# A change to a kernel

A Trainium2 kernel in Tile. Each change is traced through the code before it is run; then its result is given, and at the end why.

## The inputs

From the reference program:

~~~python
D_MODEL = 2048
BATCH = 1
SEQ = 512
DEPTH = 1
CHUNK = 64
HEAD_DIM = 128
N_HEADS_SB = 8
N_HEADS_FOX = 8
W_SB = N_HEADS_SB * HEAD_DIM
W_FOX = N_HEADS_FOX * HEAD_DIM
MIX_WIDTH = W_SB + W_FOX
IN_COLS = 3 * W_SB + 3 * W_FOX + N_HEADS_FOX
D_FF = 4 * D_MODEL
Q_BLOCK = 128
EPS = 1e-6
kernel_name = "hybrid_stickbreaking_fox_block"
_drawn_inputs = setup_inputs
def setup_inputs(seed: int = 0) -> dict:
    key = jax.random.key(seed)
    ks = jax.random.split(key, 12)
    f32 = jnp.float32
    x = jax.random.normal(ks[0], (BATCH, SEQ, D_MODEL), f32)
    g_attn = 1.0 + 0.05 * jax.random.normal(ks[1], (DEPTH, D_MODEL), f32)
    w_in = jax.random.normal(ks[2], (DEPTH, D_MODEL, IN_COLS), f32) * D_MODEL ** -0.5
    b_f = jax.random.uniform(ks[3], (DEPTH, N_HEADS_FOX), f32, 1.0, 4.0)
    g_out_sb = 1.0 + 0.05 * jax.random.normal(ks[4], (DEPTH, W_SB), f32)
    g_out_fox = 1.0 + 0.05 * jax.random.normal(ks[5], (DEPTH, W_FOX), f32)
    w_out = jax.random.normal(ks[6], (DEPTH, MIX_WIDTH, D_MODEL), f32) * MIX_WIDTH ** -0.5
    g_mlp = 1.0 + 0.05 * jax.random.normal(ks[7], (DEPTH, D_MODEL), f32)
    w_up = jax.random.normal(ks[8], (DEPTH, D_MODEL, D_FF), f32) * D_MODEL ** -0.5
    w_down = jax.random.normal(ks[9], (DEPTH, D_FF, D_MODEL), f32) * D_FF ** -0.5
    g_final = 1.0 + 0.05 * jax.random.normal(ks[10], (D_MODEL,), f32)
    return {"x": x, "g_attn": g_attn, "w_in": w_in, "b_f": b_f,
            "g_out_sb": g_out_sb, "g_out_fox": g_out_fox, "w_out": w_out,
            "g_mlp": g_mlp, "w_up": w_up, "w_down": w_down, "g_final": g_final}
def setup_inputs(seed=0):
    import zlib
    import numpy as np
    out = dict(_drawn_inputs(seed))
    spreads = {}
    factors = {}
    for name, (base, spread) in spreads.items():
        noise = np.random.default_rng([zlib.crc32(name.encode()), seed]).standard_normal(out[name].shape)
        drawn = base * np.exp(spread * noise) if base else spread * noise
        out[name] = __import__('jax').numpy.asarray(drawn.astype(out[name].dtype))
    for name, factor in factors.items():
        out[name] = (out[name] * factor).astype(out[name].dtype)
    return out
~~~

## The kernel

This version passes the check below. Parts that the changes do not touch are left out, as marked.

~~~python
from contextlib import ExitStack
import concourse.bass as bass
import concourse.tile as tile
from concourse import mybir
from concourse._compat import with_exitstack
from concourse.masks import make_identity
F32 = mybir.dt.float32
F32R = mybir.dt.float32r
AF = mybir.ActivationFunctionType
ALU = mybir.AluOpType
PSUM = bass.MemoryType.PSUM
P = 128
NT = 512
TB = NT // P
D = 2048
KC = D // P
NH = 8
# ... lines 18 to 28 left out
def block_kernel(ctx, tc, x, g_attn, w_in, b_f, g_out_sb, g_out_fox, w_out, g_mlp, w_up, w_down, g_final, y):
# ... lines 30 to 34 left out
    cp = ctx.enter_context(tc.tile_pool(name="const", bufs=1))
# ... lines 36 to 42 left out
    def split(hi, lo, src, scale=None):
        if scale is None:
            ins = act.copy(hi, src)
            lows[0] = dve.tensor_tensor(lo, src, hi.bitcast(F32), op=ALU.subtract)
        else:
            ins = act.mul(hi, src, scale)
            lows[0] = dve.scalar_tensor_tensor(lo, src, scale, hi.bitcast(F32), op0=ALU.mult, op1=ALU.subtract)
        return ins
    more_parts, turn = [], [0]
    def hi_lo(n):
# ... lines 53 to 56 left out
        return [wp.tile([P, 2 * NT], F32R, tag=f"w{c}", name=f"w{c}")[:, :n] for c in "hl"]
    def mm3(out, sh, sl, mh, ml, first, last):
        pe.matmul(out, sh, mh, start=first, stop=False, skip_group_check=True)
        pe.matmul(out, sh, ml, start=False, stop=False, skip_group_check=True)
        return pe.matmul(out, sl, mh, start=False, stop=last, skip_group_check=True)
# ... lines 62 to 75 left out
    def u_tile(c):
        return tuple(up.tile([P, NT], F32R, tag=f"u{p}{c}", name=f"u{p}") for p in "hl")
    ident = cp.tile([P, P], F32, name="ident")
    make_identity(nc, ident)
    g_rows = cp.tile([KC, P], F32, name="g_rows")
    act.dma_start(g_rows, g_attn[0].rearrange("(h p) -> h p", p=P))
    act.preload_act_table_set("natural_log_exp_and_others")
    g_in = cp.tile([P, KC], F32, name="g_in")
    g_rest = cp.tile([P, KC + 2 * NH], F32, name="g_rest")
    g_up, g_sb, g_fx = g_rest[:, :KC], g_rest[:, KC:KC + NH], g_rest[:, KC + NH:]
# ... lines 86 to 99 left out
    ROOMS = [f"f{c}{p}" for c in "hl" for p in A_ORDER]
    EARLY = [ROOMS[i] for i in (0, 1, 2, 3, 12, 13, 6, 7)]
    form1 = ctx.enter_context(tc.tile_pool(name="form1", bufs=1, reuse_waits="tile"))
    h4 = [[form1.tile([P, 4, NT], F32R, tag=EARLY[2 * i + j], name=f"h{c}{i}") for j, c in enumerate("HL")] for i in range(KC // 4)]
    hH, hL = ([h4[k // 4][c][:, k % 4, :] for k in range(KC)] for c in range(2))
# ... lines 105 to 107 left out
    K8 = KC // 2
    def v_columns(h):
        return 2 * WSB + h * P if h < NH else o0 + 2 * WSB + (h - NH) * P
    class Plan:
        def __init__(self):
            self.jobs = []
        def at(self, t, f, *args):
            self.jobs.append((t, len(self.jobs), f, args))
        def run(self):
            for _, _, f, args in sorted(self.jobs, key=lambda j: j[:2]):
                f(*args)
    class Piece:
        def __init__(self, src, a, b):
            self.src, self.a, self.b = src, a, b
        def load(self):
            self.raw = wp.tile([P, self.a, self.b], F32, tag="wraw", name="wraw")
            sp.dma_start(self.raw, self.src)
        def source(self):
            return self.raw
        def cast(self):
            self.hi, self.lo = (w.rearrange("p (a b) -> p a b", a=self.a) for w in hi_lo(self.a * self.b))
            act.copy(self.hi, self.source())
        def low(self):
            lows[0] = dve.tensor_tensor(self.lo, self.source(), self.hi.bitcast(F32), op=ALU.subtract)
        def plan(self, plan, load, cast, low):
            plan.at(load, self.load)
            plan.at(cast, self.cast)
            plan.at(low, self.low)
            return self
    def q_piece(i, which, half):
        h = order[i]
        c0 = (o0 if h >= NH else 0) + h % NH * P + which * WSB
        return Piece(w_in[half * K8 * P:(half + 1) * K8 * P, c0:c0 + P].rearrange("(a p) c -> p a c", p=P), K8, P)
    manual = tc.manual_schedule(engines={pe.engine, act.engine, dve.engine, sp.engine})
    manual.__enter__()
    first_piece = q_piece(0, 0, 0)
    with ExitStack() as stage:
        vf = stage.enter_context(tc.tile_pool(name="vf", bufs=1, reuse_waits="tile"))
        vq = [stage.enter_context(tc.tile_pool(name="vq0", bufs=1, side="right", reuse_waits="tile"))]
        vps = [stage.enter_context(tc.tile_pool(name=f"v{c}", bufs=1, space=PSUM, reuse_waits="tile")) for c in "xyz"]
        trp = stage.enter_context(tc.tile_pool(name="tr0", bufs=2, space=PSUM, reuse_waits="tile"))
        HALVES = slice(0, 4), slice(4, 8)
        x1 = vf.tile([P, 2, K8, 2 * P], F32, tag="e0", name="x1")
        x11, x21 = x1[:, 0], x1[:, 1]
        x12, f5 = (vf.tile([P, K8, 2 * P], F32, tag=f"e{i}", name=name) for i, name in ((1, "x12"), (2, "f5")))
        def bank(c):
            return vps["xyz".index(c)].tile([P, 2, NT], F32, tag=c, name=f"v{c}")
        def vtile(i):
            return vq[min(i, 1)].tile([P, K8, NV], F32, tag=f"q{i}", name=f"q{i}")
        def stored(i):
            return vq[0].tile([P, 2, NV], F32, tag=f"s{i}", name=f"s{i}")
        vrows = w_in.rearrange("(s a p) c -> s p a c", s=2, p=P)
        xr_cm = tc.tile_pool(name="xr", bufs=1, side="right", reuse_waits="tile")
        xr = xr_cm.__enter__()
        xt = [xr.tile([P, 2, TB, NT], F32, name=f"x{c}") for c in "ab"]
        plan = Plan()
        def x_block(k):
            c = k // 4
            return xt[c % 2][:, c // 2]
        def load_x(k, n):
            i = k % 4
            sp.dma_start(x_block(k)[:, :, i * P:(i + n) * P], xq[:, :, k * P:(k + n) * P])
        def columns(out, v, n):
            ps = trp.tile([P, NT], F32, tag="tr", name="trg")
            pe.transpose(ps[:, :n], v, ident[:n, :n])
            dve.tensor_copy(out, ps[:, :n])
        turned = {}
        def turn_x(k):
            ps = turned[k] = trp.tile([P, NT], F32, tag="tr", name="tr")
            for t in range(TB):
                pe.transpose(ps[:, t * P:(t + 1) * P], x_block(k)[:, t, k % 4 * P:(k % 4 + 1) * P], ident)
        def x_high(k):
            act.mul(hH[k], turned[k], g_in[:, k:k + 1])
        def x_low(k):
            dve.scalar_tensor_tensor(hL[k], turned[k], g_in[:, k:k + 1], hH[k].bitcast(F32), op0=ALU.mult, op1=ALU.subtract)
        def x_more(k):
            dve.tensor_scalar(x1[:, :, k, :], turned[k].rearrange("p (s n) -> p s n", s=2), g_in[:, k:k + 1], None, op0=ALU.mult)
        def x_right(k):
            act.mul(x12[:, k - K8, :], turned[k][:, :2 * P], g_in[:, k:k + 1])
        def x_sum(k):
            dve.scalar_tensor_tensor(f5[:, k - K8, :], turned[k][:, 2 * P:], g_in[:, k:k + 1], x21[:, k - K8, :], op0=ALU.mult, op1=ALU.add)
        def square_x(half, t):
            x_ = xt[half][:, :, t, :]
            act.activation(x_, x_, AF.Square, accum_out=ss1[:, t, half:half + 1])
        Y, Z = bank("y"), bank("z")
        first_ps = [Y[:, 0], Y[:, 1], Z[:, 0], Z[:, 1]]
# ... lines 194 to 199 stand in the diff
                mm3(first_ps[t][:, :m], hH[j][:, ts], hL[j][:, ts], piece.hi[:, i, :], piece.lo[:, i, :], j == 0, j == KC - 1)
        seq = [j for k in range(K8) for j in (k, k + K8)]
        t0, step = 6.5, 1.93
        mm_at = {j: t0 + step * n for n, j in enumerate(seq)}
        pieces = {}
        for j in (0, K8):
            pieces[j] = Piece(w_rows[0][:, j // K8:j // K8 + 1, c0:c0 + m], 1, m), 0
# ... lines 207 to 213 stand in the diff
            plan.at(-50 + i, f, *args)
# ... lines 215 to 237 stand in the diff
        def load_quadrant(group, name, i):
            t_ = quads[group][name] = vtile(i)
            s, j = int(name[0]) - 1, int(name[1]) - 1
            c0 = v_columns(order[2 if group == 1 else 8]) + j * NV
            for a in range(0, K8, 2):
                sp.dma_start(t_[:, a:a + 2], vrows[s][:, a:a + 2, c0:c0 + NV])
        plan.at(mm_at[5], load_quadrant, 1, "21", 0)
        TV = mm_at[KC - 1] + step - 0.2
        rows_ = xr.tile([KC + 2 * NH, P], F32, name="rows")
        def load_rows():
            i = 0
            for r in (g[0].rearrange("(h p) -> h p", p=P) for g in (g_mlp, g_out_sb, g_out_fox)):
                sp.dma_start(rows_[i:i + r.shape[0], :], r)
                i += r.shape[0]
            sp.dma_start(bf, b_f.to_broadcast([P, NH]))
        def take_rows():
            columns(g_rest, rows_, KC + 2 * NH)
            dve.tensor_scalar(g_rest[:, KC:], g_rest[:, KC:], -0.5 / P, None, op0=ALU.mult)
        plan.at(mm_at[5] + 0.5, load_rows)
        plan.at(TV + 0.6, take_rows)
        def sums_of_x(p, a):
            out, u, v = {7: (x21, x11, x21), 6: (x11, f5, x11)}[p]
            dve.tensor_tensor(out[:, a], u[:, a], v[:, a], op=ALU.subtract)
        plan.at(mm_at[5] + 2.0, sums_of_x, 7, HALVES[0])
        plan.at(mm_at[6] + 2.0, sums_of_x, 6, HALVES[0])
        plan.at(TV + 0.9, sums_of_x, 7, HALVES[1])
        for t in range(TB):
            plan.at(TV - 2.4 + (0, 1.8, 3.6, 5.6)[t], square_x, 1, t)
        S = {}
        first_v = [None]
        def copy_first(i, ps):
            if i == 0:
                first_v[0] = wp.tile([P, TB, 2 * P], F32, tag="wraw", name="v0")
            act.copy(first_v[0][:, 2 * i:2 * i + 2], ps[:, :, :2 * P])
            act.copy(gates[:, 2 * i:2 * i + 2], ps[:, :, 2 * P:m])
            if i == 1:
                sp.dma_start(vd[0], first_v[0])
        plan.at(TV + 4.3, copy_first, 0, Y)
        plan.at(TV + 6.5, copy_first, 1, Z)
        class Product(Piece):
            def __init__(self, p, group, a, T, first):
                self.p, self.a0, self.T, self.group = p, a, T, group
                self.a, self.b, self.first = 2, NV, first
                self.names = {1: ("11",), 2: ("21",), 3: ("22",), 5: ("11", "12", "11"), 6: ("11", "22", "11"),
                              4: ("21", "21", "11"), 7: ("12", "22", "12")}[p]
            def source(self):
                return quads[self.group][self.names[0]][:, self.a0:self.a0 + 2]
            def sum(self):
                out, u, v = (quads[self.group][n][:, self.a0:self.a0 + 4] for n in self.names)
                dve.tensor_tensor(out, u, v, op=ALU.subtract)
            def left(self, k):
                p = self.p
                if p in (1, 2, 4):
                    i, j = {1: (0, 0), 2: (1, 0), 4: (1, 1)}[p]
                    return [h[k + i * K8][:, j * 2 * P:(j + 1) * 2 * P] for h in (hH, hL)]
                return [h[:, k, :] for h in S[p]]
            def multiply(self):
                ps = self.T[0]
                for t in range(2):
                    ts = slice(t * P, (t + 1) * P)
                    for i in range(2):
                        k = self.a0 + i
                        lh, ll = self.left(k)
                        mm3(ps[:, t, :NV], lh[:, ts], ll[:, ts], self.hi[:, i, :], self.lo[:, i, :],
                            self.first and k == 0, k == K8 - 1)
        def new_bank(T, c):
            T[0] = bank(c)
        TP = 8.45
        def product(p, group, T, t, new=None, leads=(6.4, 4.2, 2.6)):
            if new is not None:
                plan.at(t - 0.01, new_bank, T, new)
            for n, a in enumerate(range(0, K8, 2)):
                w = Product(p, group, a, T, new is not None)
                tm = t + TP / 4 * n
                if len(w.names) > 1 and a % 4 == 0:
                    plan.at(tm - leads[0], w.sum)
                if group == 1 and p == 2:
                    plan.at(t + (-3.3, -1.5, 0.3, 2.3)[n], w.cast)
                    plan.at(t + (-1.5, -0.3, 2.2, 4.0)[n], w.low)
                elif group == 1 and p == 1:
                    plan.at(t + (-3.35, -1.25, 0.85, 2.95)[n], w.cast)
                    plan.at(t + (-2.45, -0.15, 1.95, 4.15)[n], w.low)
                else:
                    plan.at(tm - leads[1], w.cast)
                    plan.at(tm - leads[2], w.low)
# ... lines 323 to 326 left out
            f = wp.tile([P, 4, 2 * P], F32, tag="wraw", name="f3")
            dve.tensor_tensor(f, x12[:, a], x11[:, a], op=ALU.subtract)
            f3.append(f)
        def form_tiles(p):
            if p == 3:
                t_ = vf.tile([P, 2, K8, 2 * P], F32R, tag="e0", name="s3")
                S[p] = [t_[:, 0], t_[:, 1]]
            else:
                S[p] = [vf.tile([P, K8, 2 * P], F32R, tag=f"e{i}", name=f"s{p}") for i in PLACES[p]]
        def form_source(p, i):
            return f3[i] if p == 3 else {5: f5, 6: x11, 7: x21}[p][:, HALVES[i]]
# ... lines 338 to 343 left out
        def make_left(p, high, low):
            for i in range(2):
                plan.at(TV + high[i], form_high, p, i)
                plan.at(TV + low[i], form_low, p, i)
# ... lines 348 to 377 left out
            return wp.tile([P, 2, NV], F32, tag="wraw", name="s2")
# ... lines 379 to 430 left out
    with tc.tile_pool(name="att", bufs=1, side="right", reuse_waits="tile") as at, \
# ... lines 432 to 443 left out
        plan = Plan()
# ... lines 445 to 468 left out
        def gates_3():
            cps = now["cps"] = atp.tile([P, TB, 2 * NH], F32, tag="o", name="cps")
            for t in range(TB):
                for i in range(t + 1):
                    pe.matmul(cps[:, t, :], utri if i == t else onesr, lf[:, i, :], start=(t == 0 and i == 0),
                              stop=(i == t), skip_group_check=True)
# ... lines 475 to 485 left out
        def project(i, which, piece, half, k0, k1):
            if half == 0 and k0 == 0:
                ps_of[i, which] = acc.tile([P, NT], F32, tag="acc", name="accq")
            for a in range(k0, k1):
                k = half * K8 + a
                mm3(ps_of[i, which], piece.hi[:, a, :], piece.lo[:, a, :], hH[k], hL[k], k == 0, k == KC - 1)
# ... lines 492 to 501 left out
        def low_u(i, which):
            hi, lo = u_of[i, which]
            dve.tensor_tensor(lo, now["qf"], hi.bitcast(F32), op=ALU.subtract)
        def v_tiles():
            return tuple(at.tile([P, TB, 2 * P], F32R, tag=f"v{c}", name=f"v{c}", bufs=2) for c in "hl")
# ... lines 507 to 530 left out
        class Head:
            def __init__(self, i):
                self.i, self.h = i, order[i]
            def scores(self):
                q, k = u_of[self.i, 0], u_of[self.i, 1]
                s = atp.tile([P, 1536], F32, tag="s", name="s")
                for i in (3, 2, 0, 1):
                    n = (i + 1) * P
                    qs = slice(i * P, (i + 1) * P)
# ... lines 540 to 561 left out
            def plan_fox(self, plan, t):
                h = self.h - NH
                def load():
# ... lines 565 to 584 left out
                for dt, f in ((-4.0, load), (10.85, start), (14.6, maxed), (16.8, soft), (20.1, scale)):
# ... lines 586 to 602 left out
            def product(self):
                v, hs = v_of[self.i // 2], slice(self.i % 2 * P, (self.i % 2 + 1) * P)
# ... lines 605 to 609 left out
                for j in range(TB):
                    n = NT - j * P
                    js = slice(OFF_T[j], OFF_T[j] + n)
# ... lines 613 to 646 left out
        class WeightSums:
            def __init__(self, m, ds, place):
                self.m, self.ds, self.place, self.n = m, ds, place, len(ds) * NT
            def load(self, sides=(0, 1)):
# ... lines 651 to 659 left out
            def low(self, i):
# ... lines 661 to 665 left out
            def high_6(self):
                self.hi = at.tile([P, 2, NT], F32R, tag="thi", name="thi")[:, 0]
                act.copy(self.hi, self.q[3][:, :NT])
            def low_6(self):
                t2 = self.q[3][:, :NT]
                dve.tensor_tensor(t2.bitcast(F32R), t2, self.hi.bitcast(F32), op=ALU.subtract)
                sp.dma_start(whigh[:, self.m // 2, self.m % 2], self.hi.bitcast(F32))
# ... lines 673 to 675 left out
        def whole(m, t):
            w = WeightSums(m, (0, 1), lambda: mixed[:, :NH].rearrange("p (q a) n -> p q (a n)", a=2))
            for dt, f in ((-15.0 if m else 6.5, lambda: w.load((0,))), (2.7 if m else 6.6, lambda: w.load((1,))),
                          (21.5, lambda: w.high(0)), (22.3, lambda: w.low(0)), (TPER + 1.75, lambda: w.high(1)),
                          (TPER + 2.5, lambda: w.low(1)), (TPER + 3.3, lambda: w.sum(0)), (TPER + 6.7, lambda: w.sum(1)), (TPER + 6.8, lambda: w.store(0, 2)),
# ... lines 681 to 683 left out
        def half(m, d, n):
# ... lines 685 to 687 left out
            jobs = [(17.6 if n == 8 else 8.3, w.load)]
            if d == 0:
                c, a = (23.2, (1.75, 2.4, 3.1, 3.8, 5.6, 6.4)) if n > 7 else (16.4, (5.5, 6.3, 7.0, 9.0, 12.0, 17.4))
                jobs += [(c, lambda: w.high(0)), (c + 0.7, lambda: w.low(0)), (c + 1.2, lambda: w.sum(0)), (c + 2.0, lambda: w.sum(1))]
                jobs += [(TPER + dt, f) for dt, f in zip(a, (lambda: w.high(1), lambda: w.low(1), lambda: w.sum(2), lambda: w.sum(3), w.high_6, w.low_6))]
                jobs += [(TPER + a[-1] + 0.1, w.store)]
            else:
                at_ = (23.7, 24.4, 25.1, TPER + 2.4) if n > 8 else [TPER + dt for dt in (2.4, 3.1, 6.4, 7.1)]
                jobs += [(dt, lambda j=j: w.sum(j)) for j, dt in enumerate(at_)] + [(at_[-1] + 0.1, w.store)]
            for dt, f in jobs:
                plan.at(t + dt, f)
        def last_values(pieces, step, t):
            if step == 0 and t == 0:
                banks = [accs[1].tile([P, NT], F32, tag="acc", name="accv") for _ in range(2)]
                now["v"] = [banks[t_ // 2][:, t_ % 2 * 2 * P:(t_ % 2 + 1) * 2 * P] for t_ in range(TB)]
            ts = slice(t * P, (t + 1) * P)
            for i in range(4):
                k = 4 * step + i
                mm3(now["v"][t], hH[k][:, ts], hL[k][:, ts], pieces[step].hi[:, i, :], pieces[step].lo[:, i, :],
                    k == 0 and t % 2 == 0, k == KC - 1)
# ... lines 708 to 716 left out
        for n in range(2 * NH + 1):
            t = TPER * n
            i_s, i_o = n - 1, n - 2
            if n < 2 * NH:
                pieces = []
                for a, (which, hf) in enumerate(((0, 0), (0, 1), (1, 0), (1, 1))):
                    if n + a == 0:
                        pieces.append(first_piece)
                        continue
                    cast, low = ((-11.7, -6.9), (0.3, 5.4), (5.6, 10.9), (12.45, 13.95))[a]
                    if n == 1 and a == 0:
                        cast, low = -7.0, -5.0
                    if n == 0:
                        cast, low = ((0, 0), (0.3, 1.5), (3.0, 5.0), (10.9, 13.0))[a]
                    pieces.append(q_piece(n, which, hf).plan(plan, t + cast - 16, t + cast, t + low))
# ... lines 732 to 734 left out
                for a, k0, k1, dt in marks:
                    plan.at(t + dt, project, n, (0, 0, 1, 1)[a], pieces[a], a % 2, k0, k1)
# ... lines 737 to 740 left out
            else:
                pieces = []
                for a in range(4):
# ... lines 744 to 746 left out
                    cast, low = ((-11.7, -6.9), (0.3, 3.3), (9.0, 10.0), (13.0, 14.5))[a]
                    pieces.append(w.plan(plan, t + cast - 16, t + cast, t + low))
                unit = 0
                for a in range(4):
                    for tt in range(TB):
                        dt = 1.45 * unit + (0 if unit < 2 else 1.95) + (0 if unit < 13 else 1.1)
                        plan.at(t + dt, last_values, pieces, a, tt)
# ... lines 754 to 756 left out
            if 0 <= i_s < 2 * NH:
                H = heads[i_s]
                ts = t + 6.45 if n < 2 * NH else t + 2.95
                plan.at(ts, H.scores)
                (H.plan_sb if H.h < NH else H.plan_fox)(plan, ts - 6.45)
# ... lines 762 to 834 left out
    class Unit:
        def __init__(self, u):
            self.u = u
            cols = slice(2 * u * P, 2 * (u + 1) * P)
# ... lines 839 to 841 left out
            if u >= 2:
                self.load(0)
                self.load(1)
            self.A = None
            self.both = u >= 2
        def load(self, i, a=slice(0, KC // 2)):
            if a.start == 0:
                self.raw = rw.tile([P, KC // 2, 2 * P], F32, tag="rw", name="wu")
# ... lines 850 to 864 left out
        def parts(self, p):
            src = self.source(p)
            hi, lo = self.room(p)
            split(hi, lo, src)
            return hi, lo
        def multiply(self, p, parts):
            hi, lo = parts
# ... lines 872 to 877 left out
            if self.both:
                narrow_first = p in (2, 3, 4)
                for narrow in (narrow_first, not narrow_first):
                    for a in PAIRS:
                        last = a == PAIRS[-1] and narrow != narrow_first
                        if narrow:
                            ins = pe.matmul(ps[:, 2 * P:], lo[:, a, :], f_parts(p, a)[0], start=False, stop=last, skip_group_check=True)
                        else:
                            ins = pe.matmul(ps, hi[:, a, :], f_both(p, a), start=a == PAIRS[0] and p in (1, 5), stop=last, skip_group_check=True)
                return ins
            if p == 2:
                pe.matmul(self.rest, hi[:, 0, :], f_parts(p, PAIRS[0])[0], start=True, stop=True, skip_group_check=True)
            for a in PAIRS:
                ins = mm3(ps, hi[:, a, :], lo[:, a, :], *f_parts(p, a), a == PAIRS[0] and p in (1, 5), a == PAIRS[-1])
# ... lines 892 to 896 left out
        def copies(self, p):
# ... lines 898 to 905 left out
            t1, t2 = slice(0, 2 * P), slice(2 * P, NT)
# ... lines 907 to 913 left out
        def sums(self, p):
            t1, t2 = slice(0, 2 * P), slice(2 * P, NT)
# ... lines 916 to 926 left out
        def finish(self, p):
            if self.both:
                self.copies(p)
                self.sums(p)
                if p == 3:
                    for _ in self.squares():
# ... lines 933 to 939 left out
            t1, t2 = slice(0, 2 * P), slice(2 * P, NT)
# ... lines 941 to 958 left out
    A, B, C = (q.tile([P, 2, NT], F32, name=f"acco{c}") for c, q in zip("abc", (aps, bps, cps)))
# ... lines 960 to 970 left out
    def out_piece(p, db, m0):
        hi, lo = (w.rearrange("p (a b) -> p a b", a=2) for w in hi_lo(2 * NT))
        if db == 0 and p in (1, 2):
            begun_ = [sp.dma_start(w.bitcast(F32), wraws[p - 1][:, m0 // 2, i]) for i, w in enumerate((hi, lo))][1]
        elif db == 0 and p == 6:
            begun_ = sp.dma_start(hi.bitcast(F32), whigh[:, m0 // 2])
            sp.dma_start(lo.bitcast(F32), wsums[:, m0 // 2, 3, db])
        else:
            raw = out_weights(p, db, m0)
            casts[0] = split(hi, lo, raw[0])
            begun_ = raw[1]
        ps = {2: B[db], 5: C, 3: C}.get(p, A[db])
        for t in range(2):
            ts = slice(t * P, (t + 1) * P)
            for i in range(2):
                mm3(ps[:, t, :], G[p][0][:, m0 + i, ts], G[p][1][:, m0 + i, ts], hi[:, i, :], lo[:, i, :],
                    m0 + i == 4 and p in (1, 5, 2), m0 + i == 3)
        return begun_
    def out_weights(p, db, m0):
        raw = wp.tile([P, 2, NT], F32, tag="wraw", name="wo")
        cols = slice(db * NT, (db + 1) * NT)
# ... lines 992 to 998 left out
    first_loads = [(u, k, slice(a, a + 2)) for u in range(2) for k in range(2) for a in range(0, KC // 2, 2)]
    hr, quarter = [[None, None], [None, None]], {}
    def begin(t, j, db):
        if t + j + db == 0:
            quarter[t, j] = wp.tile([P, 2, NT], F32, tag="wraw", name="x2")
# ... lines 1004 to 1006 left out
    def take(p, db):
        q, ps = {1: ((0, 0), A[db]), 5: ((1, 1), C), 6: ((0, 1), A[db]), 2: ((0, 0), B[db]), 7: ((1, 1), A[db]),
                 3: ((0, 1), C), 4: ((1, 0), A[db])}[p]
        for t in range(2) if p == 4 else [slice(0, 2)]:
# ... lines 1011 to 1031 left out
    def left_form(p, db, j):
        if F[p][db] is None:
            F[p][db] = form.tile([P, 4, 2, 2 * P], F32R, tag=f"f{'hl'[db]}{p}", name=f"f{p}")
        a_form(p, hr[db][j], [F[p][db][:, 2 * j:2 * j + 2, c, :] for c in range(2)])
    pending = []
    for db in range(2):
        if db == 1:
            begin(0, 0, db)
        else:
# ... lines 1041 to 1056 left out
            begin(0, 0, db)
# ... lines 1058 to 1061 left out
        for i, p in enumerate(G_ORDER):
            for m0 in (2,) if db == 0 and p in (1, 2) else (4, 6, 0, 2):
# ... lines 1064 to 1067 left out
                if (db or p in (3, 4)) and m0 in (6, 2) and first_loads:
                    with tc.issue_after(ins.ins):
                        u, k, a = first_loads.pop(0)
                        units[u].load(k, a)
                if db == 0 and p in (6, 5, 7) and m0 == 2:
                    with tc.issue_after(ins.ins):
                        begin(*{6: (0, 1), 5: (1, 1), 7: (1, 0)}[p], db)
# ... lines 1075 to 1083 left out
            if db == 1 and p == 2:
                begin(0, 1, db)
                begin(1, 1, db)
            if db == 1 and p == 3:
                begin(1, 0, db)
# ... lines 1089 to 1116 left out
    for u0, n in GROUPS:
        ufd[u0, n] = {p: dp.tile([P, 2, n, 2 * P], F32, name=f"ufd{p}_{u0}") for p in range(1, 8)}
# ... lines 1119 to 1124 left out
        st = wp.tile([P, 2, 2, 2 * P], F32R, tag="wraw", name="st")
# ... lines 1126 to 1136 left out
        st = wp.tile([P, 2, NT], F32R, tag="wraw", name="su")
# ... lines 1138 to 1142 left out
    UF_AT = dict(zip(ORDER, (1, 5, 6, 2, 7, 4, 3)))
    SUM_AT = dict(zip(ORDER[1:], (1, 5, 6, 2, 7, 4)))
# ... lines 1145 to 1162 left out
    def multiply_down(ps, p, u0, hi, lo, first, last):
        m = hi.shape[1]
        for t in range(2):
            ts = slice(t * P, (t + 1) * P)
            for u in range(m):
                mm3(ps[:, t, :], uf[p][:, 0, u0 + u, ts], uf[p][:, 1, u0 + u, ts], hi[:, u, :], lo[:, u, :],
# ... lines 1169 to 1189 left out
    def second(p, b, db, n):
        src = down_source(p, b, 0, n)
        ps = M1[db] if p == 1 else dps.tile([P, 2, NT], F32, tag="dps", name="accd")
        for u0 in range(0, n, 2):
            m = min(2, n - u0)
            hi, lo = down_room(m)
            casts[0] = split(hi, lo, src[:, u0:u0 + m, :])
            multiply_down(ps, p, u0, hi, lo, u0 == 0 and p != 1, u0 + m == n)
# ... lines 1198 to 1201 left out
        r = wp.tile([P, 2, NT], F32, tag="wraw", name="xr")
# ... lines 1203 to 1269 left out
        if w is not None and k not in srcs and k not in rooms:
# ... lines 1271 to 1273 left out
        if w is not None and k not in rooms:
            rooms[k] = w.room(p)
            act.copy(rooms[k][0], srcs[k])
    def step_low(k):
        w, p = at_step(k)
        if w is not None and k in srcs:
            hi, lo = rooms[k]
            lows[0] = dve.tensor_tensor(lo, srcs.pop(k), hi.bitcast(F32), op=ALU.subtract)
# ... lines 1282 to 1340 left out
    def last_weights(n, at_):
# ... lines 1342 to 1344 left out
        for u in range(2):
            t_ = at_[u]([P, 2, 2, NT], f"ws{n}_{u}")
# ... lines 1347 to 1350 left out
    def last_hidden(u, *tiles):
        us[u] = []
        for i in range(2):
            t_ = tiles[i]([P, 2, NT], f"us{u}_{i}")
# ... lines 1355 to 1357 left out
    pieces = [(p, db) for db in range(2) for p in (2, 3, 7, 4)]
# ... lines 1359 to 1365 left out
    with tc.manual_schedule(engines={pe.engine, act.engine, dve.engine}):
        for k in range(-4, len(down)):
# ... lines 1368 to 1391 left out
            if k < 0:
                continue
# ... lines 1394 to 1398 left out
            if g > 2 and pieces and i == 1 and u0 == 0:
                residual.append(add_residual(*pieces.pop(0)))
# ... lines 1401 to 1413 left out
    in_w = lambda shape, name: wp.tile(shape, F32R, tag="wraw", name=name)
# ... lines 1415 to 1426 left out
    def last_product(t, n, *banks):
        ts = slice(t * P, (t + 1) * P)
        parts = [slice(0, NT)] if (t, n) != (TB - 1, 3) else [slice(0, 2 * P), slice(2 * P, NT)]
        for ps, cols in zip(banks, parts):
            for i in range(4):
                wh, wl = ws[n, i // 2]
                mul = mm3(ps[:, cols], *(h[:, ts] for h in us[i // 2][i % 2]), wh[:, i % 2, cols], wl[:, i % 2, cols],
                          i == 0, i == 3)
        order_ = ExitStack()
        for j, (ps, cols) in enumerate(zip(banks, parts)):
# ... lines 1437 to 1541 left out
~~~

## The check

Each version is built for the chip and then run in the instruction-level simulator with its race detector on. The run must end, and the outputs must be finite and agree with the reference within bounds. A version can fail by a data race, a semaphore race, a deadlock, NaN or inf, wrong values, a read of memory that it has not written, or a refusal by the build. The simulator fills memory that was never written with NaN and refuses most reads of bytes that still belong to an earlier tile. Tile gives a tile its slot at its first write; tiles of one tag take their slots in the order in which the code first writes them, while other ready work may be reordered; a deadlock over slots is found when the kernel is built.

## Change 1, to the kernel above

~~~diff
--- before.py
+++ after.py
@@ -194,6 +194,18 @@
         w_rows = w_in.rearrange("(s a p) c -> a p s c", s=2, p=P)
         c0, m = v_columns(order[0]), 2 * P + NH
         w_of = {}
+        still = f5[:, K8 - 1, :P]
+        idle_ps = bank("x")
+        def settle():
+            dve.memset(still, 0.0)
+        def keep_busy(n):
+            for _ in range(n):
+                pe.matmul(idle_ps[:, 0, :P], still, still, start=True, stop=True)
+        def first_part(j, piece, i, part):
+            for t in range(TB):
+                ts = slice(t * P, (t + 1) * P)
+                a, b = (hH[j], piece.hi) if part == "hh" else (hH[j], piece.lo) if part == "hl" else (hL[j], piece.hi)
+                pe.matmul(first_ps[t][:, :m], a[:, ts], b[:, i, :], start=j == 0 and part == "hh", stop=False, skip_group_check=True)
         def first_values(j, piece, i, half):
             for t in (2 * half, 2 * half + 1):
                 ts = slice(t * P, (t + 1) * P)
@@ -207,7 +219,7 @@
         for k in range(1, K8):
             w = Piece(w_rows[k][:, :, c0:c0 + m], 2, m)
             pieces[k], pieces[k + K8] = (w, 0), (w, 1)
-        begin = [(load_x, 0, 1), (pieces[0][0].load,), (load_x, 8, 1), (pieces[8][0].load,), (load_x, 1, 1), (load_x, 9, 1),
+        begin = [(load_x, 0, 1), (pieces[0][0].load,), (load_x, 8, 2), (pieces[8][0].load,), (load_x, 1, 1),
                  (pieces[1][0].load,), (load_x, 2, 2), (load_x, 10, 2), (pieces[2][0].load,), (pieces[3][0].load,),
                  (load_x, 4, 4), (load_x, 12, 4)]
         for i, (f, *args) in enumerate(begin):
@@ -215,23 +227,28 @@
         for k in range(K8):
             t, j = mm_at[k], k + K8
             for jj, dt in ((k, 0.0), (j, step)):
+                if k == 0:
+                    for part, wait in zip(("hh", "lh", "hl"), (0.0, 0.6, 1.1)):
+                        plan.at(t + dt + wait, first_part, jj, *pieces[jj], part)
+                    continue
                 for half in range(2):
                     plan.at(t + dt + 0.74 * half, first_values, jj, *pieces[jj], half)
             w = pieces[k][0]
             if k == 0:
                 w8 = pieces[8][0]
-                jobs = [(-5.0, turn_x, k), (-4.0, x_high, k), (-3.9, w.cast), (-3.5, x_low, k), (-3.4, w.low), (-3.3, x_more, k),
-                        (0.1, turn_x, j), (0.2, x_high, j), (0.3, w8.cast), (0.35, x_right, j), (0.4, x_low, j), (0.5, w8.low), (0.6, x_sum, j)]
+                jobs = [(-64.5, keep_busy, 12), (-5.0, turn_x, k), (-4.9, keep_busy, 3), (-4.0, x_high, k), (-3.9, w.cast), (-3.5, x_low, k), (-3.4, w.low), (-3.3, x_more, k),
+                        (0.1, turn_x, j), (0.2, x_high, j), (0.3, w8.cast), (0.85, x_right, j), (0.4, x_low, j), (0.5, w8.low), (0.6, x_sum, j)]
             else:
                 dt = mm_at[k - 1] - t
-                jobs = [(-2.95, turn_x, k), (-2.2, x_high, k), (-1.5, x_low, k), (-0.75, x_more, k),
+                jobs = [(-1.9 if k == 1 else -2.95, turn_x, k), (-1.85 if k == 1 else -2.2, x_high, k), (-1.5, x_low, k), (-0.75, x_more, k),
                         (-1.02, turn_x, j), (-0.3, x_high, j), (0.4, x_right, j), (0.85, x_low, j), (1.6, x_sum, j),
-                        (dt + (1.2 if k == 1 else -1.5), w.cast), (dt + (1.3 if k == 1 else -0.05), w.low)]
+                        (-1.8 if k == 1 else dt - 1.5, w.cast), (-1.4 if k == 1 else dt - 0.05, w.low)]
                 if k > 3:
                     jobs.append((-14.0, w.load))
             for dt, f, *args in jobs:
                 plan.at(t + dt, f, *args)
-        plan.at(-60, columns, g_in, g_rows, KC)
+        plan.at(-60, settle)
+        plan.at(-55, columns, g_in, g_rows, KC)
         for t in range(TB):
             plan.at(mm_at[4 + t] + 0.8, square_x, 0, t)
         quads = {1: {}, 2: {}}
~~~

### Trace

1. Hunks in order.
 - Hunk 1: adds `still = f5[:, K8 - 1, :P]` (tile `f5`, tag e2, pool vf), `idle_ps = bank("x")` (PSUM tag x, two banks), and `settle`, `keep_busy` and `first_part`.
 - Hunk 2: `load_x, 8, 2` replaces the loads of blocks 8 and 9. The list `begin` drops from 13 entries to 12.
 - Hunk 3: for k = 0 the products of j = 0 and j = 8 go through `first_part` in three parts. `keep_busy` runs twice. The times of `x_right(8)` and of `turn_x`, `x_high`, cast and low for k = 1 move. `settle` goes in at -60 and `columns` moves to -55.

2. The times by hand. `mm_at` advances 1.93 per entry of `seq = 0, 8, 1, 9, 2, ...`, so mm_at[0] = 6.5, mm_at[8] = 8.43, mm_at[1] = 10.36, mm_at[9] = 12.29, mm_at[2] = 14.22 and mm_at[15] = 35.45. `Plan.run` sorts by time and then by insertion.
 - Start: settle -60, keep_busy(12) at 6.5 - 64.5 = -58, columns -55, loads from -50 to -39.
 - PE: turn_x(0) 1.5, keep_busy(3) 1.6, hh0 6.5, turn_x(8) 6.6, lh0 7.1, hl0 7.6, hh8 8.43, turn_x(1) 8.46, lh8 9.03, turn_x(9) 9.34, hl8 9.53, first_values(1) 10.36.
 - ACT: x_high(0) 2.5, cast0 2.6, x_high(8) 6.7, cast8 6.8, x_right(8) 7.35, x_high(1) 8.51, cast1 8.56, cast2 8.86, x_high(9) 10.06.
 - DVE: x_low(0) 3.0, low0 3.1, x_more(0) 3.2, x_low(8) 6.9, low8 7.0, x_sum(8) 7.1, x_low(1) 8.86, low1 8.96, x_more(1) 9.61.

3. Does `keep_busy` read bytes that nobody wrote? `dve.memset(still, 0.0)` runs at -60 and covers f5[:, 7, 0:128]. The matmuls at -58 and 1.6 read exactly that slice, as stationary and as moving operand. Both come after the memset in program order, and the dependency is tracked on the tile. Closed by `plan.at(-60, settle)` against -58.

4. Is the added matmul legal? The operands are F32 in SBUF, 128 partitions by 128 columns. The output `idle_ps[:, 0, :P]` is fp32 in PSUM, 512 bytes inside one 2 KiB bank. TensorE writes only PSUM, which this does. A plain fp32 matmul is allowed, since the matmul loads fp32 weights itself. No F32R operand is involved, so no rounding producer is needed. Each call has start and stop true, so the group is closed every time and 0 is written.

5. Can the zeros left in `f5` reach a result? `x_sum(k)` writes `f5[:, k - K8, :]` over all 256 columns. k = 15 covers index 7, the memset slice included. Its time is 3.86 * 7 + 6.5 + 1.6 = 35.12, far after the last read at 1.6. The write after read between PE and DVE is ordered by Tile. `sums_of_x` for p = 6 with HALVES[0] at mm_at[6] + 2.0 reads only indices 0 to 3, which x_sum(8) to x_sum(11) write. The slot of e2 is merely taken sooner. No later e2 tile can precede it, since `f5` is still the first writer of that tag in the printed code.

6. Does `idle_ps` collide with another PSUM user? vps x, y and z hold 2 banks each and trp holds 2, so 8 banks were reserved before and still are. Y and Z are separate tags. The next tile of tag x comes through `new_bank` for the products, and its first write waits for all accessors of `idle_ps`, the last at 1.6. The printed product times are relative to calls in lines left out, but likely well after 1.6. The next user starts its sum with `self.first and k == 0`, so the `has_written` bits left by the idle matmuls are cleared. The Trainium skill's PSUM page says that a first matmul clears the bits of the bank on its quadrants. No stale zero or old bit survives.

7. Does `first_part` equal `mm3`? `mm3` adds sh·mh, sh·ml and sl·mh. The parts are hh = hH·hi, hl = hH·lo and lh = hL·hi, so the same three terms in another order. `start=j == 0 and part == "hh"` is true once per t, on four different banks Y[:,0], Y[:,1], Z[:,0] and Z[:,1]. hh0 at 6.5 is the first write to each. For j = 8 start is false and the sum continues. `stop` comes from `first_values` with j = 15, still the last of seq. The call `first_part, jj, *pieces[jj], part` gives (0, Piece, 0, "hh") and (8, Piece, 0, "hh"), matching the signature; hi is [P, 1, 264] and i = 0.

8. Are the parts' operands written first, and do the attributes exist? `hi` and `lo` are set by cast0 at 2.6 and cast8 at 6.8, before 6.5 and 8.43. lh0 needs x_low(0) at 3.0 and hl0 needs low0 at 3.1. hh8 needs x_high(8) and cast8, lh8 needs x_low(8) at 6.9, hl8 needs low8 at 7.0. All precede. A middle trip, k = 3, takes the unchanged branch through `first_values`.

9. Is every x block still loaded? `load_x(8, 2)` has c = 2, so xt[0][:, 1], columns 0 to 256, from xq columns 8P to 10P: blocks 8 and 9. Blocks 0, 1, 2-3, 10-11, 4-7 and 12-15 remain. Each of the 16 blocks is named once, so no read is left without a writer.

10. Does the transpose ring of two slots deadlock? The order is trg, tr0, tr8, tr1, tr9, tr2. turn_x(1) at 8.46 waits for tr0's readers, the last x_more(0) at 3.2. turn_x(9) at 9.34 waits for tr8's readers: x_high(8) 6.7, x_low(8) 6.9, x_sum(8) 7.1, x_right(8) 7.35. turn_x(2) at 11.27 waits for x_more(1) at 9.61. turn_x(10) at 13.2 waits for x_sum(9) at 11.96. All waits point backwards in plan order. `turned[1]` is set at 8.46, before x_high(1) at 8.51.

11. ACT and DVE both read tr8's bank. x_right(8) now follows x_sum(8) instead of preceding it. The engines may not be in one bank together, and Tile orders same-bank pairs in program order, so x_right waits for x_sum. x_sum reads x21[:, 0], which x_more(0) wrote at 3.2. No cycle arises.

12. Could the wider spread of the parts close a cycle over the hi/lo rooms? Their buffer count is in lines left out. Casts still run 0, 8, 1, 2. With two rooms, cast1 at 8.56 waits for the readers of piece 0's hi, done at 7.1. cast2 at 8.86 waits for the readers of piece 8's hi, ending with lh8 at 9.03; hl0 and hl8 hold back only low1 and low2. On PE, before 9.53, turn_x(9) needs tr8's readers and x block 9, whose load stands before `pieces[8]` on SP, and hl8 needs low8; those readers and low8 are issued on ACT and DVE before cast2. With more rooms the waits are older. No cycle.

13. wraw: the order of loads is unchanged. low1 moves from 7.8 to 8.96, behind x_low(1). That needs turn_x(1) and x block 1, whose load stands before pieces[1], [2] and [3] on SP. A held SP queue therefore cannot starve it.

14. `columns` at -55 sits after the idle matmuls on PE and after the memset on DVE. g_in is written there, before x_high(0) at 2.5.

15. Weighing: no fault was met. The riskiest new access is the borrowed bank `idle_ps`, closed by its last use at 1.6 and the later starting matmul. Next is the borrowed slice of `f5`, closed by x_sum(15) rewriting it whole. The unseen room counts leave a small remainder. A pass is forecast.

Verdict before the run: it passes the check (chance of passing: 90 in 100).

### Result

The version passed the check.

## Why change 1 passed

A near version deadlocked:

~~~text
DeadlockException: Deadlock detected!
Tile wraw_169 (needed by I-170, InstDMACopy from kernel.py::124) is waiting for a slot of tag 'wraw' (without tag= or offset=, a tile's tag is its name) of pool 'w' (bufs=3); all of that tag's slots are held by wraw_160, wraw_163, wraw_167.
If the tiles on a line above must be live at the same time, raise bufs= for their tag or give some of them another tag.
  line 1554, in kernel: with _tile.TileContext(nc, schedule_with_timeline_sim=True) as tc:
~~~

From that version to this one:

~~~diff
--- before.py
+++ after.py
@@ -195,5 +195,5 @@
         c0, m = v_columns(order[0]), 2 * P + NH
         w_of = {}
-        still = xt[1][:, 0, 0, :P]
+        still = f5[:, K8 - 1, :P]
         idle_ps = bank("x")
         def settle():
@@ -201,5 +201,5 @@
         def keep_busy(n):
             for _ in range(n):
-                pe.transpose(idle_ps[:, 0, :P], still, still)
+                pe.matmul(idle_ps[:, 0, :P], still, still, start=True, stop=True)
         def first_part(j, piece, i, part):
             for t in range(TB):
~~~

The easiest break was a loop through the three `wraw` slots. SP issues in plan order, so `pieces[3]`'s load stands before `load_x, 4, 4` and needs the slot of piece 8. That slot is freed by `w8.cast` and `w8.low`, which stand behind `x_high` and `x_low` of block 8 and so need `turn_x(8)` on TensorE, behind `keep_busy(3)` at 1.6.

The near version had `still = xt[1][:, 0, 0, :P]`, which is x block 4. `load_x, 4, 4` at -40 writes those bytes before `keep_busy(3)` reads them. TensorE therefore waited for that load, which sat on SP behind `pieces[3]`'s load: a cycle.

The message fits. Counting tiles and SP loads together along `begin`, with piece 8's tile as 160, gives 163, 167 and 169 for the tiles of pieces 1, 2 and 3 and 170 for piece 3's load. So the holders 160, 163 and 167 match pieces 8, 1 and 2, and 169 matches piece 3.

Here `still = f5[:, K8 - 1, :P]` is written before 1.6 only by `dve.memset(still, 0.0)`. Its next writer is `x_sum(15)` at 35.12, so `keep_busy` waits for no DMA through `still`. The deciding rule, that a read follows the latest earlier write in traced order while each queue keeps its order, comes from the code and the message. The swap of transpose for matmul alters no wait.

On a chip. No chip run of this version is shown, and a pass in the simulator leaves that open.

The trace in hindsight. The forecast was right. Steps 3 and 5 decided it: the memset is the only writer of the slice before both `keep_busy` calls, and `x_sum(15)` at 35.12 follows them. The trace never joined the `wraw` slots, the SP queue and `keep_busy` into one chain; step 13 asked only about low1 and x block 1. Step 6 rested on left-out product times and step 12 on a left-out room count; the pass settles that neither deadlocks in the check.

To carry over. When filler matmuls borrow a buffer, find the last write traced before each filler call. If it is a DMA queued behind loads that wait for slots, check whether freeing those slots needs work queued behind the filler.
